# A change to a kernel

A Trainium2 kernel in raw Bass. Each change is traced through the code before it is run; then its result is given, and at the end why.

## The inputs

From the reference program:

~~~python
D_MODEL = 1024
BATCH = 1
SEQ = 256
DEPTH = 1
ATT_Q_HEADS = 8
ATT_KV_HEADS = 2
ATT_HEAD_DIM = 64
WINDOW = 128
ATT_BLOCK = 128
GLA_HEADS = 4
GLA_DK = 64
GLA_DV = 128
GLA_GATE_RANK = 16
GLA_GATE_NORMALIZER = 16.0
GLA_CHUNK = 64
N_EXPERTS = 32
TOP_K = 4
D_EXPERT = 1024
SWIGLU_LIMIT = 7.0
SWIGLU_ALPHA = 1.702
MOE_BLOCK = 128
NORM_EPS = 1e-6
ATT_WIDTH = ATT_Q_HEADS * ATT_HEAD_DIM
ATT_KV_WIDTH = ATT_KV_HEADS * ATT_HEAD_DIM
GLA_K_WIDTH = GLA_HEADS * GLA_DK
GLA_V_WIDTH = GLA_HEADS * GLA_DV
MIX_WIDTH = ATT_WIDTH + GLA_V_WIDTH
IN_SPLITS = (ATT_WIDTH, ATT_KV_WIDTH, ATT_KV_WIDTH, GLA_K_WIDTH, GLA_K_WIDTH, GLA_V_WIDTH, GLA_V_WIDTH, GLA_GATE_RANK)
IN_WIDTH = 2 * ATT_WIDTH + 2 * ATT_KV_WIDTH + 2 * GLA_K_WIDTH + 2 * GLA_V_WIDTH + GLA_GATE_RANK - ATT_WIDTH
HEAD_DIM = 64
D_MIX = D_MODEL
RG_WIDTH = 3 * D_MIX // 8
HG_WIDTH = 3 * D_MIX // 8
SC_WIDTH = D_MIX - RG_WIDTH - HG_WIDTH
RG_HEADS = RG_WIDTH // HEAD_DIM
HG_HEADS = HG_WIDTH // HEAD_DIM
def setup_inputs(seed=0):
    out = dict(first_inputs(seed))
    for name, value in second_inputs(seed + 1).items():
        if name != "x":
            out[name + "_2"] = value
    for name, value in third_inputs(seed + 2).items():
        if name != "x":
            out[name + "_3"] = value
    return out
def setup_inputs(seed=0):
    import zlib
    import numpy as np
    out = dict(_drawn_inputs(seed))
    spreads = {}
    factors = {'rg_b_r_2': 8.0, 'rg_b_i_2': 5.813}
    for name, (base, spread) in spreads.items():
        noise = np.random.default_rng([zlib.crc32(name.encode()), seed]).standard_normal(out[name].shape)
        drawn = base * np.exp(spread * noise) if base else spread * noise
        out[name] = __import__('jax').numpy.asarray(drawn.astype(out[name].dtype))
    for name, factor in factors.items():
        out[name] = (out[name] * factor).astype(out[name].dtype)
    return out
~~~

## The kernel

This version passes the check below. Parts that the changes do not touch are left out, as marked.

~~~python
from contextlib import ExitStack
import numpy as np
import concourse.bass as bass
from concourse import mybir
F32 = mybir.dt.float32
F32R = mybir.dt.float32r
I32 = mybir.dt.int32
ALU = mybir.AluOpType
ACT = mybir.ActivationFunctionType
AX = mybir.AxisListType
MUL, ADD, SUB, MAX, MIN = ALU.mult, ALU.add, ALU.subtract, ALU.max, ALU.min
T = 256
DM = 1024
KC = 8
SLOT = 2048
NSLOT = 4
NP = 3
CAP = 64
NE = 32
# ... lines 20 to 22 left out
NFF = 11
NEG = -1e30
ALPHA = 4 ** 0.25
# ... lines 26 to 31 stand in the diff
EARLY = ("tri", "swa1", "iota", "ids", "idcol", "keyrow", "keycol", "ranks", "capof", "r64", "r128", "r256", "b32", "pick2", "fold")
def const_arrays():
    f32 = np.float32
    c = {}
    c["ident"] = np.eye(128, dtype=f32)
# ... lines 37 to 101 left out
        self.sem, self.n, self.value, self.known, self.total = sem, 0, {}, None, 1
# ... lines 103 to 114 left out
class Plan:
    def __init__(self, nc, ctx, A, out):
        self.nc, self.ctx, self.A, self.out = nc, ctx, A, out
        self.counts, self.t, self.n_tiles = {}, {}, 0
        self.V, self.plist = {}, {}
        self.ps = [ctx.enter_context(nc.psum_tensor(f"bank{i}", [128, 512], F32)) for i in range(8)]
        self.loads, self.units, self.raws, self.first = [], [], {}, {}
# ... lines 122 to 128 left out
    def cc(self, name):
        tile, a, n = CONST_COLS[name]
        return self.t[tile][:, a:a + n]
# ... lines 132 to 136 left out
        self.drains, self.held, self.before, self.of = {}, {}, {}, {}
# ... lines 138 to 144 left out
    def up(self, name, *key, frees=None, by=1):
        sem = self.sem(name)
        c = self.counts[name]
        c.n += by
        if key:
            if key in c.value:
                raise ValueError(f"{name} {key} twice")
            c.value[key] = c.n
        if frees is not None:
            self.drains[frees] = (name, c.n)
        return sem, by
    def at(self, name, *key):
        sem = self.sem(name)
        if not key:
            return sem, self.counts[name].n
        known = self.counts[name].known
        return sem, (1 if known is None else known[key])
    def total(self, name):
        return self.sem(name), self.counts[name].total
    def mark(self, name, *key):
        self.sem(name)
        self.counts[name].value[key] = self.counts[name].n
    def mm(self, *key):
        return self.at("mm_done", *key)
    def act(self, *key):
        return self.at("act_done", *key)
    def dve(self, *key):
        return self.at("dve_done", *key)
    def pool(self, *key):
        return self.at("pool_done", *key)
    def MM(self, *key):
        return self.up("mm_done", *key)
    def ACT(self, *key, frees=None):
        return self.up("act_done", *key, frees=frees)
    def DVE(self, *key, frees=None):
        return self.up("dve_done", *key, frees=frees)
    def POOL(self, *key):
        return self.up("pool_done", *key)
    def bank(self, e, *key, hold=False):
        b = self.rotation.pop(0)
        if not hold:
            self.rotation.append(b)
        old, self.held[b] = self.held.get(b), key
        self.of[key] = b
        if old is not None and self.known_drain is not None:
            name, value = self.known_drain[old]
            e.wait_ge(self.sem(name), value)
        return self.ps[b]
    def release(self, *key):
        self.rotation.append(self.of[key])
    def got(self, *key):
        return self.ps[self.of[key]]
    def unit(self, name, src, a, b):
# ... lines 198 to 203 left out
    def slot(self, j):
        src, a, b, _, _ = self.loads[j]
        return self.t["ring"][0:src.shape[0], j % NSLOT, 0:a * b].rearrange("p (a b) -> p a b", a=a)
    def landed(self, j):
        return self.sem(f"landed{j % NSLOT}"), 16 * (j // NSLOT + 1)
    def raw_at(self, name):
        j = self.raws[name][1]
        return self.slot(j), self.landed(j)
    def border(self, name):
        self.raws[name] = (len(self.raws),)
    def past(self, engine, name):
        self.behind[engine] = self.raws[name][0] + 1
    def half(self, which, u):
        j, a, b, _ = self.units[u]
# ... lines 218 to 221 left out
    def lo_at(self, u):
        return self.sem("lo_done"), u + 1
    def used(self, u):
        return self.sem("unit_done"), u + 1
# ... lines 226 to 228 left out
        return 4 * p + 2 * max(0, p - 1) + c
# ... lines 230 to 236 stand in the diff
        return self.sem("expert_used"), m + 1
    def may_split(self, engine, u, upto):
        return u < min(upto, len(self.units)) and self.units[u][3] <= self.behind[engine]
def met(k, e, *name, of=("mm_done", "unit_done", "act_done", "dve_done", "pool_done")):
    for flag in of:
        e.wait_ge(*k.at(flag, "meet", *name))
def meet(k, e, own, *name):
    for flag in own:
        k.mark(flag, "meet", *name)
    met(k, e, *name)
PE_, ACT_, DVE_, POOL_ = ("mm_done", "unit_done"), ("act_done",), ("dve_done",), ("pool_done",)
def split_act(k, e, upto):
    while k.may_split("act", k.next_hi, upto):
# ... lines 250 to 252 left out
        e.wait_ge(*k.landed(j))
        if u >= NP:
            e.wait_ge(*k.used(u - NP))
# ... lines 256 to 262 left out
def loads_sp(k, e, begin, end):
    for j in range(begin, end):
        src, a, b, _, _ = k.loads[j]
        if j >= NSLOT:
            _, _, _, flag, key = k.loads[j - NSLOT]
# ... lines 268 to 297 left out
def unit_mm(k, e, bank, u, xhi, xlo, tok=(), parts=None):
    _, kk, n, _ = k.units[u]
# ... lines 300 to 327 left out
        for i, bank in enumerate(banks):
# ... lines 329 to 335 left out
def upper_act(k, e, nm, gain, bias, hi, n=KC, key="hi", frees=False):
    for c in range(n):
# ... lines 338 to 340 left out
        inc = k.ACT(nm, key, c, frees=(nm, "turn", c // 2) if frees else None)
# ... lines 342 to 347 left out
def value_dve(k, e, nm, gain, bias, c, *key):
    x, src = k.t["x"][:, c, :], k.got(nm, "turn", c // 2)[:, c % 2 * 256:(c % 2 + 1) * 256]
    inc = k.DVE(*key, frees=(nm, "turn", c // 2))
# ... lines 351 to 359 left out
            e.tensor_tensor(pair(lo, i), two(k.got(nm, "turn", i)[:, :]), pair(hi, i).bitcast(F32), SUB).then_inc(*k.DVE(nm, "lo", i, frees=(nm, "turn", i)))
# ... lines 361 to 395 left out
        e.tensor_scalar(quarter(t["unit"], b, h), quarter(t["xa"], b, h), mv[:, b, 1:2], None, MUL).then_inc(*k.DVE(nm, "unit", b, h))
# ... lines 397 to 416 left out
def chain_dve(k, e, nm, src, row, then, frees=None):
# ... lines 418 to 421 left out
        e.tensor_tensor(quarter(t["unit"], b, h), src(b, h), row[:, h * 512:(h + 1) * 512], MUL).then_inc(*k.DVE(frees=frees and frees(b, h)))
# ... lines 423 to 496 left out
    bank = k.bank(e, nm)
# ... lines 498 to 516 left out
        bank = k.bank(e, nm, c)
# ... lines 518 to 560 left out
def decay_dve(k, e, nm, q, kk, g, n, S, between=None):
# ... lines 562 to 565 left out
    for li in range(10):
        if li < 8:
            h = LEVELS[li + 1]
            nb, r, v = decay_views(k, nm, n, h)
            P, E = v(k.t[f"{nm}P{r}"]), v(k.t[f"{nm}E{(li + 1) % 2}"])
            e.wait_ge(*k.dve())
            e.tensor_tensor(E, P, P[:, :, h - 1:h].to_broadcast([128, nb, 2 * h]), SUB).then_inc(*k.DVE(nm, "E", li + 1))
        if 0 < li < 9:
            h, i = LEVELS[li], li % 2
            nb, r, v = decay_views(k, nm, n, h)
            E = v(k.t[f"{nm}E{i}"])
# ... lines 577 to 599 left out
def decay_act(k, e, nm, between=None):
    for li in range(9):
        if li < 8:
            E = k.t[f"{nm}E{(li + 1) % 2}"]
# ... lines 604 to 650 left out
def lay_params(k, g, names, early, ctx):
    rows, where = 0, []
# ... lines 653 to 656 left out
    PT = k.sb(f"PT{g}", [128, nt * 128], F32, ctx)
    PR = [k.sb(f"PR{g}_{i}", [128, 128], F32, early) for i in range(nt)]
    moves = []
    for name, n, r0 in where:
        ap = flat_param(k.A, name)
        k.V[name] = PT[:, r0:r0 + (n + 127) // 128]
        done = 0
        while done < n:
# ... lines 665 to 669 left out
            else:
                moves.append((PR[ti][pr:pr + 1, 0:n - done], ap[done:n].rearrange("(r c) -> r c", r=1)))
                done = n
    k.plist[g] = (PT, PR, moves)
# ... lines 674 to 681 left out
def params_pe(k, e, g):
    e.wait_ge(*k.total(f"params{g}"))
    for i, t in enumerate(k.plist[g][1]):
        e.transpose(k.bank(e, "params", g, i)[:, 0:128], t, k.cc("ident")).then_inc(*k.MM("params", g, i))
def params_dve(k, e, g):
    PT, PR, _ = k.plist[g]
    for i in range(len(PR)):
        e.wait_ge(*k.mm("params", g, i))
        e.tensor_copy(PT[:, i * 128:(i + 1) * 128], k.got("params", g, i)[:, 0:128]).then_inc(*k.DVE("params", g, i, frees=("params", g, i)))
    k.mark("dve_done", "params", g)
def start_act(k, e):
    A, t, n = k.A, k.t, 128
# ... lines 694 to 698 left out
    A, t, n = k.A, k.t, 128
# ... lines 700 to 730 left out
def ada_units(k, which):
    W = wview(k.A["w_ada"][0])
    for i in which:
        for h in range(2):
            k.raw(("ada", i, h), W[:, 4 * h:4 * h + 4, i * 512:(i + 1) * 512], 4, 512, "mm_done", "ada", i, h)
def ada_pe(k, e, i):
    bank = k.bank(e, "ada", i)
    for h in range(2):
        u, landed = k.raw_at(("ada", i, h))
# ... lines 740 to 743 left out
        t.then_inc(*k.MM("ada", i, h))
def flip_pe(k, e, i):
    row = k.t[f"row{i % 2}"]
    if i in ROW_TILES:
        bank = k.bank(e, "gate", i)
        e.wait_ge(*k.act("ada", i))
        e.matmul(bank[:, :], k.t["pick"], row).then_inc(*k.MM("flip", i))
        return
    e.wait_ge(*k.act("ada", i))
    for j in range(4):
        t = e.matmul(k.mod_bank[:, 4 * i + j:4 * i + j + 1], row[:, j * 128:(j + 1) * 128], k.t["pick"][:, 0:1])
    t.then_inc(*k.MM("flip", i))
def ada_act(k, e, i):
    if i >= 2:
        e.wait_ge(*k.mm("flip", i - 2))
    e.wait_ge(*k.mm("ada", i, 1))
    e.activation(k.t[f"row{i % 2}"], k.got("ada", i)[:, :], ACT.Copy).then_inc(*k.ACT("ada", i, frees=("ada", i)))
    k.past("act", ("ada", i, 1))
def gate_row_act(k, e, i):
    n, j = ROW_TILES[i]
# ... lines 764 to 785 stand in the diff
def first_pe(k, e):
    k.mod_bank = k.bank(e, "mod", hold=True)
    e.wait_ge(*k.total("ident_in"))
    e.wait_ge(*k.total("c_in"))
    e.transpose(k.bank(e, "c")[:, 0:KC], k.t["c"], k.cc("ident")[0:KC, 0:KC]).then_inc(*k.MM("c"))
    e.wait_ge(*k.dve("c"))
    for i in range(4):
        ada_pe(k, e, i)
        if i == 0:
            params_pe(k, e, 0)
# ... lines 796 to 800 left out
def first_act(k, e):
    e.wait_ge(*k.mm("c"))
    e.activation(k.t["sc"], k.got("c")[:, 0:KC], ACT.Tanh, scale=0.5).then_inc(*k.ACT("c"))
# ... lines 804 to 808 left out
def first_dve(k, e):
    t = k.t
    e.wait_ge(*k.act("c"))
    silu_dve(k, e, t["sc"], k.got("c")[:, 0:KC], t["sc"], 1.0)
    k.mark("dve_done", "c")
    k.drains[("c",)] = ("dve_done", k.counts["dve_done"].n)
    rms_dve(k, e, "pre1")
    params_dve(k, e, 0)
    e.wait_ge(*k.mm("flip", 3))
    e.tensor_tensor(t["mod"][:, 0:16], k.mod_bank[:, 0:16], k.V["b_ada"][:, 0:16], ADD).then_inc(*k.DVE())
    e.wait_ge(*k.dve())
    e.scalar_tensor_tensor(t["s1"], t["mod"][:, 8:16], 1.0, k.V["g_pre_mix"], ADD, MUL).then_inc(*k.DVE("mod", 0))
    k.past("dve", ("ada", 3, 1))
# ... lines 822 to 843 stand in the diff
def in_unit_pe(k, e, n):
    t, g = k.t, IN_ORDER[n]
    unit_mm(k, e, k.bank(e, "w_in", n), k.first["w_in"] + n, t["m_hi"], t["m_lo"], [j for j in range(2) if 2 * g + j in W_IN_TOK])
def in_unit_act(k, e, n):
# ... lines 848 to 850 left out
    e.wait_ge(*k.used(u))
    bank = k.got("w_in", n)
    inc = k.ACT("in", n, frees=None if g in (2, 7, 8) else ("w_in", n))
    if g == 3:
        e.activation(flat(t["gq"]), bank[:, :], ACT.Copy, scale=0.125).then_inc(*inc)
    elif g == 4:
        e.activation(flat(t["gk"]), bank[:, :], ACT.Copy).then_inc(*inc)
    elif g == 9:
        e.activation(t["ga"], bank[0:16, 0:256], ACT.Copy).then_inc(*inc)
    elif g in (5, 6):
        h = 2 * (g - 5)
        e.activation(t["gv"][:, :, h:h + 2, :].rearrange("p b j c -> p j b c"),
                     bank[:, :].rearrange("p (j b c) -> p j b c", j=2, b=2), ACT.Copy).then_inc(*inc)
    elif g in (7, 8):
# ... lines 865 to 878 left out
def keys_dve(k, e):
    e.wait_ge(*k.act("v"))
    bank = k.got("w_in", 5)
    for half in range(2):
        src = bank[64 - half * 64:128 - half * 64, 0:256]
        inc = k.DVE("keys", frees=("w_in", 5)) if half else k.DVE()
# ... lines 885 to 889 left out
def mixer_pe(k, e):
    t, u0 = k.t, k.first["w_in"]
    tick = Ticks(k, e, ada_next_pe)
# ... lines 893 to 896 left out
    bank = k.bank(e, "gla", "gate")
# ... lines 898 to 919 left out
    tick(1)
    in_unit_pe(k, e, 9)
    swa_values_pe(k, e, 0)
    spread_pe(k, e, "glan", t["rr"], t["pick"])
    tick(1)
    swa_turn_pe(k, e, 1)
    tick(1)
    swa_values_pe(k, e, 1)
# ... lines 928 to 934 stand in the diff
        return 64, 31, "e0", "P64"
# ... lines 936 to 951 left out
def gla_sums_dve(k, e):
# ... lines 953 to 956 left out
    e.wait_ge(*k.total("const_in"))
    e.wait_ge(*k.dve())
    for l in range(3):
        r, mid, _, P = gla_views(k, l)
# ... lines 961 to 966 left out
def gla_less_dve(k, e, l):
    r, mid, E, P = gla_views(k, l)
    v = lambda a: a.rearrange("p (n h) -> p n h", h=r)
    P, E = v(k.t["gla" + P]), v(k.t["gla" + E])
    e.wait_ge(*k.dve())
    e.tensor_tensor(E, P, P[:, :, mid:mid + 1].to_broadcast([128, 512 // r, r]), SUB).then_inc(*k.DVE("gla", "E", l))
def gla_exp_act(k, e, l):
    t = k.t
    r, mid, E, _ = gla_views(k, l)
# ... lines 976 to 984 left out
def gla_times_dve(k, e, l):
    t = k.t
    r, mid, E, _ = gla_views(k, l)
    Q, K_, E = t[f"glaqe{l % 2}"], t[f"glake{l % 2}"], t["gla" + E]
# ... lines 989 to 1001 left out
def gla_keep_dve(k, e, l):
    S = k.t["S"]
# ... lines 1004 to 1006 left out
    for c in range(2):
        e.wait_ge(*k.mm("gla", "score", l, c))
        for par in range(2):
            key = ("gla", "score", l, c, par)
            bank, h = k.got(*key), 2 * c + par
            inc = k.DVE("gla", "keep", l, c, par, frees=key)
# ... lines 1013 to 1023 left out
        bank = k.bank(e, "gla", "out", h0)
        for h in (h0, h0 + 1):
            decay_out(k, e, t["S"], h, lambda b, h=h: t["gv"][:, b, h, :], bank[:, (h - h0) * 256:(h - h0 + 1) * 256], "gla", "out", h)
def mixer_act(k, e):
    t = k.t
    tick = Ticks(k, e, ada_next_act)
# ... lines 1030 to 1059 left out
    tick(1)
# ... lines 1061 to 1065 left out
    tick(1)
    in_unit_act(k, e, 9)
    swa_parts_act(k, e, 0)
# ... lines 1069 to 1076 stand in the diff
        e.wait_ge(*k.dve("mixed", i))
# ... lines 1078 to 1084 stand in the diff
    splits_dve(k, e, 4)
    splits_dve(k, e, 5)
    e.wait_ge(*k.mm("gla", "gate"))
    for j in range(2):
        e.tensor_scalar(t["g"][:, j, :], k.got("gla", "gate")[:, j * 256:(j + 1) * 256], k.V["b_gla_gate"][:, j:j + 1], None, ADD) \
            .then_inc(*(k.DVE("gla", "z", frees=("gla", "gate")) if j else k.DVE()))
    gla_sums_dve(k, e)
    gla_times_dve(k, e, 0)
    k.past("dve", ("ada", 4, 1))
# ... lines 1094 to 1128 left out
    row_gate_dve(k, e, "g1", "g1_in", 5)
    swa_turn_dve(k, e, 2)
    swa_parts_dve(k, e, 1)
    e.wait_ge(*k.mm("flip", 9))
    e.tensor_tensor(t["mod"][:, 24:40], k.mod_bank[:, 24:40], k.V["b_ada"][:, 24:40], ADD).then_inc(*k.DVE(frees=("mod",)))
    e.wait_ge(*k.dve())
    e.scalar_tensor_tensor(t["s2"], t["mod"][:, 32:40], 1.0, k.V["g_pre_ffn"], ADD, MUL).then_inc(*k.DVE())
    for i in (2, 3):
# ... lines 1137 to 1145 stand in the diff
def row_gate_dve(k, e, n, sem, last):
    g, rows = k.t[n], k.t["scrap"]
    e.wait_ge(*k.total(sem))
    e.wait_ge(*k.act("grow", last))
    e.tensor_tensor(g, g, rows[:, 0, :], ADD).then_inc(*k.DVE())
    e.wait_ge(*k.dve())
    e.tensor_tensor(g, g, rows[:, 1, :], MUL).then_inc(*k.DVE(n, "done"))
# ... lines 1153 to 1169 left out
        g, cc = gs[a // 2], a % 2
# ... lines 1171 to 1187 left out
def swa_exp_act(k, e, x):
# ... lines 1189 to 1192 left out
    for i in range(2 * w):
        par, a = divmod(i, w)
        inc = k.ACT(frees=("swa", "s", x, par)) if a == w - 1 else k.ACT()
        e.activation(t[f"sap{x % 2}"][:, i * nk:(i + 1) * nk], k.got("swa", "s", x, par)[:, a * nk:(a + 1) * nk], ACT.Exp,
                     bias=t[f"smx{x}"][:, i:i + 1], accum_out=t[f"ssm{x}"][:, i:i + 1]).then_inc(*inc)
# ... lines 1198 to 1209 left out
    e.tensor_tensor(k.t[f"sdg{x}"], over(k.cc("ident"), w), along(k.t[f"ssm{x}"][:, 0:w], 128), MUL).then_inc(*k.POOL("swa", "d", x))
# ... lines 1211 to 1214 left out
        bank = k.bank(e, "swa", "t", x, par)
# ... lines 1216 to 1233 left out
    bank = k.bank(e, "swa", "pv", x)
# ... lines 1235 to 1246 left out
def swa_parts_act(k, e, x):
    hi, src = swa_places(k, "m_hi", x)
    e.wait_ge(*k.used(k.first["w_in"] + 9))
    e.wait_ge(*k.mm("swa", "pv", x))
    e.activation(hi, src, ACT.Copy).then_inc(*k.ACT("swa", "hi", x))
def swa_parts_dve(k, e, x):
    hi, src = swa_places(k, "m_hi", x)
    lo, _ = swa_places(k, "m_lo", x)
    e.wait_ge(*k.act("swa", "hi", x))
    e.tensor_tensor(lo, src, hi.bitcast(F32), SUB).then_inc(*k.DVE("swa", "lo", x, frees=("swa", "pv", x)))
def mixer_out_pe(k, e):
    t = k.t
    acc = acc_banks(k, e, "w_out")
# ... lines 1260 to 1269 stand in the diff
    return lambda b, h: k.used(u) if b + h == 2 else k.mm(nm, "acc", b, h)
def mixer_out_act(k, e):
# ... lines 1272 to 1285 stand in the diff
            e.wait_ge(*k.mm("pre2", "turn", c // 2))
        value_dve(k, e, "pre2", t["s2"], t["mod"][:, 24:32], c, "pre2", "out", c)
def lay_start(k):
    with ExitStack() as c:
        k.sb("expert", [128, NEXP, 2 * SLOT], F32, c)
    k.sb("ring", [128, NSLOT, SLOT])
    k.sb("hi", [128, NP, SLOT], F32R)
    k.sb("lo", [128, NP, SLOT], F32R)
# ... lines 1294 to 1319 left out
    sb("sc", 128, KC), sb("c", KC, 128), sb("mod", 128, 48)
    for n in ("s1", "s2"):
        sb(n, 128, KC)
    sb("g1", 128, DM), sb("g2", 128, DM)
# ... lines 1324 to 1334 left out
def lay_mixer(k, c):
# ... lines 1336 to 1342 left out
    sb("S", 128, 4, 3, 128), sb("og", 128, 4, 256)
# ... lines 1344 to 1350 left out
    for i in range(2):
        k.t[f"glaqe{i}"], k.t[f"glake{i}"] = og[:, i * 512:(i + 1) * 512], k.t["g2"][:, i * 512:(i + 1) * 512]
# ... lines 1353 to 1360 left out
    W = wview(k.A["w_in"][0])
# ... lines 1362 to 1370 stand in the diff
UPS = [1 if slim else 2 for slim in SLIM]
OF = [[n for n, (q, _) in enumerate(GROUPS) if q == p] for p in range(NE)]
# ... lines 1373 to 1378 stand in the diff
        else:
            e.wait_ge(*k.dve("pre2", "out", c))
        q = 32 * (c % 4)
        m = e.matmul(bank[q:q + 32, 0:256], t["wr"][:, c, :], t["x"][:, c, :], start=c < 4, stop=c >= 4, skip_group_check=True)
    m.then_inc(*k.MM("logits4"))
    bank = k.bank(e, "logits")
    e.wait_ge(*k.act("logits4"))
    for b in range(2):
# ... lines 1387 to 1392 stand in the diff
    e.matmul(bank[:, 0:NE], tri, mask[:, 0, :])
# ... lines 1394 to 1396 left out
        e.matmul(bank[:, 2 * NE:3 * NE], one, mask[:, b, :], start=b == 0, stop=b == 1)
# ... lines 1398 to 1403 stand in the diff
    e.wait_ge(*k.dve("perm"))
# ... lines 1405 to 1410 stand in the diff
    if c == 0:
        bank = k.bank(e, "gT")
        e.wait_ge(*k.dve("gates"))
        for b in range(2):
            e.transpose(bank[0:NE, b * 128:(b + 1) * 128], t["gates"][:, b, :], k.cc("ident"))
        for b in range(2):
            m = e.transpose(bank[0:NE, (2 + b) * 128:(3 + b) * 128], t["posm"][:, b, :], k.cc("ident"))
        m.then_inc(*k.MM("gT"))
    elif c == 1:
        e.wait_ge(*k.act("gT"))
        e.wait_ge(*k.dve("caps"))
        bank = k.bank(e, "perm")
# ... lines 1423 to 1428 stand in the diff
                e.matmul(k.bank(e, "b2", b, hf)[:, :], t["gT"][:, b * 128:(b + 1) * 128], t["b2"][:, hf * 512:(hf + 1) * 512]).then_inc(*k.MM("b2", b, hf))
def route_act(k, e):
    t = k.t
    e.wait_ge(*k.mm("logits4"))
    e.activation(t["parts"], k.got("logits4")[:, 0:256], ACT.Copy).then_inc(*k.ACT("logits4", frees=("logits4",)))
# ... lines 1434 to 1445 stand in the diff
            e.activation(t["acc"][:, b, hf * 512:(hf + 1) * 512], k.got("b2", b, hf)[:, :], ACT.Copy).then_inc(*k.ACT("b2", b, hf, frees=("b2", b, hf)))
# ... lines 1447 to 1452 stand in the diff
    for b in range(2):
# ... lines 1454 to 1457 left out
    e.tensor_tensor(gates, L, t["best"][:, :, 0:1].to_broadcast([128, 2, NE]), SUB).then_inc(*k.DVE("gates", "less"))
# ... lines 1459 to 1468 left out
    bank = k.got("places")
# ... lines 1470 to 1504 left out
    bank = k.got("perm")[:, :].rearrange("p (i e) -> p i e", i=16)
# ... lines 1506 to 1531 left out
    bank = k.bank(e, "xs", n)
# ... lines 1533 to 1545 left out
    bank = k.bank(e, "xg", n)
# ... lines 1547 to 1551 left out
    bank = k.bank(e, "G", n)
# ... lines 1553 to 1594 left out
def bias_pe(k, e, p, banks):
    t = k.t
    for n in OF[p]:
        if SLIM[n]:
            for q in range(4):
                rows = slice(q % 2 * NE, (q % 2 + 1) * NE)
# ... lines 1601 to 1603 left out
        for j in range(2):
            rows = slice(j * NE, (j + 1) * NE)
# ... lines 1606 to 1617 left out
        bank = k.got("up", n, j)
        e.tensor_scalar(t[f"sx{j}"], bank[:, 0:512:2], 7.0, None, MIN).then_inc(*k.DVE("gate", "x", n, j))
        e.tensor_scalar(a[:, j * 256:(j + 1) * 256], bank[:, 1:512:2], 7.0, -7.0, MIN, MAX).then_inc(*k.DVE(frees=("up", n, j)))
# ... lines 1621 to 1623 left out
        e.scalar_tensor_tensor(t[f"sx{j}"], t[f"sh{j}"], 1.0, t[f"sx{j}"], ADD, MUL).then_inc(*k.DVE("gate", "half", n, j))
        e.wait_ge(*k.dve())
        e.scalar_tensor_tensor(o, o, 1.0, t[f"sx{j}"], ADD, MUL).then_inc(*(k.DVE("gate", n) if j == UPS[n] - 1 else k.DVE()))
def gate_act(k, e, n):
    for j in range(UPS[n]):
        before = [m for m in range(n) if UPS[m] > j]
# ... lines 1630 to 1634 left out
    bank = k.bank(e, "aT", n)
# ... lines 1636 to 1667 left out
def scatter_pe(k, e, n):
    t = k.t
    e.wait_ge(*k.act("Y", n))
    if SLIM[n]:
        for q in range(4):
            bank, rows = k.bank(e, "back", n, q), slice(q * 32, (q + 1) * 32)
# ... lines 1674 to 1699 left out
def experts_pe(k, e):
    for p in range(NE + 1):
        if p < NE:
            ups = {n: [k.bank(e, "up", n, j, hold=True) for j in range(UPS[n])] for n in OF[p]}
        for c in range(KC):
            if p < NE:
# ... lines 1706 to 1711 stand in the diff
            elif c == 3 and p >= 2:
                for n in OF[p - 2]:
                    scatter_pe(k, e, n)
            elif c == 4 and p + 1 < NE:
# ... lines 1716 to 1719 left out
            elif c == 6 and p + 1 < NE:
# ... lines 1721 to 1734 left out
    past = over_count(k, e)
    for n in OF[NE - 1]:
        scatter_pe(k, e, n)
    for flag in PE_:
        k.mark(flag, "meet", "experts")
    return past
def experts_act(k, e):
# ... lines 1742 to 1759 left out
    past = over_count(k, e)
    met(k, e, "experts", of=PE_)
    return past
def experts_dve(k, e):
# ... lines 1764 to 1769 left out
    for p in range(NE + 1):
        if p + 1 < NE:
            for n in OF[p + 1]:
                mark_dve(k, e, n)
# ... lines 1774 to 1779 stand in the diff
    past = over_count(k, e)
    for n in OF[NE - 1]:
# ... lines 1782 to 1790 stand in the diff
            e.wait_ge(*k.dve("idx"))
        if 1 <= p < NE:
            expert[p] = e.value_load(k.t["idx"][0:1, p:p + 1], min_val=0, max_val=NE - 1)
        if p < NE:
            W = k.A["w_mlp1"][0, expert[p]].rearrange("(c p r) n -> p c (r n)", p=128, r=2)
            for c in range(4):
# ... lines 1797 to 1802 stand in the diff
            for i in range(2):
# ... lines 1804 to 1809 stand in the diff
    return e.value_load(k.t["count"][0:1, 0:1], min_val=0, max_val=T)
def overflow_sp(k, e):
# ... lines 1812 to 1814 left out
    e.wait_ge(*k.expert_free(NE * 6 - 1))
    with e.If(e.value_load(t["count"][0:1, 0:1], min_val=0, max_val=T) >= 1):
        for x in range(NE):
            W1, W2 = wview(k.A["w_mlp1"][0, x]), wview(k.A["w_mlp2"][0, x])
            for h in range(4):
                if x or h:
                    e.wait_ge(*(k.at("slow_mm_done", x, "up", h - 1) if h else k.at("slow_mm_done", x - 1, "down", 1)))
                e.dma_start(wt, W1[:, :, h * 512:(h + 1) * 512]).then_inc(*k.up("slow_in", x, "up", h, by=16))
            for hf in range(2):
                e.wait_ge(*(k.at("slow_mm_done", x, "down", 0) if hf else k.at("slow_mm_done", x, "up", 3)))
                e.dma_start(wt, W2[:, :, hf * 512:(hf + 1) * 512]).then_inc(*k.up("slow_in", x, "down", hf, by=16))
        e.wait_ge(*k.at("slow_mm_done", NE - 1, "down", 1))
# ... lines 1827 to 1867 left out
def overflow_dve(k, e, past):
    t, b1T = k.t, k.t["b1T"]
    with e.If(past >= 1):
# ... lines 1871 to 1877 left out
        for x in range(NE):
            for h in range(4):
                for j in range(2):
# ... lines 1881 to 1884 left out
                    e.wait_ge(*k.at("slow_dve_done"))
                    e.tensor_tensor(t["s_x"], bank[:, 0:256], b1T[:, c:c + 1, x].to_broadcast([128, 256]), ADD).then_inc(*k.up("slow_dve_done"))
                    e.tensor_tensor(out, bank[:, 256:512], b1T[:, c + 1:c + 2, x].to_broadcast([128, 256]), ADD).then_inc(*k.up("slow_dve_done"))
                    e.wait_ge(*k.at("slow_dve_done"))
                    e.tensor_scalar(t["s_x"], t["s_x"], 7.0, None, MIN).then_inc(*k.up("slow_dve_done", x, h, j, "x"))
                    e.tensor_scalar(out, out, 7.0, -7.0, MIN, MAX).then_inc(*k.up("slow_dve_done"))
                    e.wait_ge(*k.at("slow_act_done", x, h, j))
                    e.wait_ge(*k.at("slow_dve_done"))
                    e.scalar_tensor_tensor(t["s_x"], t["s_th"], 1.0, t["s_x"], ADD, MUL).then_inc(*k.up("slow_dve_done"))
                    e.wait_ge(*k.at("slow_dve_done"))
                    e.scalar_tensor_tensor(out, out, 1.0, t["s_x"], ADD, MUL).then_inc(*k.up("slow_dve_done", x, h, j))
            for hf in range(2):
                for b in range(2):
                    av = t["acc"][:, b, hf * 512:(hf + 1) * 512]
                    e.wait_ge(*k.at("slow_mm_done", x, "down", hf, b))
                    e.scalar_tensor_tensor(av, k.ps[2 + b][:, :], t["gov"][:, b, x:x + 1], av, MUL, ADD).then_inc(*k.up("slow_dve_done", x, "down", hf, b))
        e.wait_ge(*k.at("slow_dve_done", NE - 1, "down", 1, 1))
    met(k, e, "experts", of=PE_)
    k.past("dve", "overflow")
    e.wait_ge(*k.dve())
def moe_out_act(k, e):
    acc = k.t["acc"]
# ... lines 1907 to 1912 stand in the diff
    k.last_dense, k.last_load = len(k.units) - 1, len(k.loads)
    k.border("overflow")
    k.wide = k.t["expert"][:, NSLOT // 2, :].rearrange("p (k n) -> p k n", k=KC)
    with ExitStack() as ci:
        bi = lambda name, *sh: k.sb(name, sh, F32, ci)
        bi("htok", 128, 2, DM)
# ... lines 1919 to 1956 left out
def normed_dve(k, e, nm, chunks):
    y, gain = k.t["y2"], k.V["mix_out_gain_2"]
# ... lines 1959 to 1982 left out
        bank = k.bank(e, "hg", "out", c)
# ... lines 1984 to 2017 left out
    for n, bd, _, _ in RG:
# ... lines 2019 to 2189 left out
        for n, bd, o, _ in RG:
# ... lines 2191 to 2209 left out
        e.tensor_tensor(y[:, 6:8, :], y[:, 6:8, :], z[:, 18:20, :], MUL).then_inc(*k.DVE("sc", "y"))
# ... lines 2211 to 2256 left out
def conv_ffn_act(k, e):
# ... lines 2258 to 2260 left out
    done = sums_done(k, "ple_proj", 0)
# ... lines 2262 to 2290 left out
    done = sums_done(k, "ple_gate")
# ... lines 2292 to 2298 left out
def conv_ffn_dve(k, e):
# ... lines 2300 to 2324 left out
    done = sums_done(k, "cf", k.cf_down[NFF - 1] - k.first["cf"])
# ... lines 2326 to 2331 left out
    xa, unit = t["xa"], t["unit"]
# ... lines 2333 to 2356 left out
    A = k.A
# ... lines 2358 to 2393 left out
def norm_act(k, e, nm, ln):
    t, mv = k.t, k.t["moments"]
    gain, bias = k.V[ln + "_g_3"], k.V[ln + "_b_3"]
# ... lines 2397 to 2426 left out
def norm_dve(k, e, nm, ln, u, scale):
    t, mv = k.t, k.t["moments"]
    gain, bias = k.V[ln + "_g_3"], k.V[ln + "_b_3"]
# ... lines 2430 to 2440 left out
        e.tensor_scalar(t["unit"][:, 1, cols], t["xa"][:, 1, cols], mv[:, 1, 0:1], mv[:, 1, 1:2], SUB, MUL).then_inc(*k.DVE(nm, "unit", 1, h))
# ... lines 2442 to 2451 left out
        e.scalar_tensor_tensor(t["unit"][:, b, :], t["xa"][:, b, :], mv[:, b, 0:1], t["rows"][:, 0, :], SUB, MUL).then_inc(*k.DVE())
# ... lines 2453 to 2456 left out
        e.scalar_tensor_tensor(t["unit"][:, b, :], t["unit"][:, b, :], mv[:, b, 1:2], t["rows"][:, 1, :], MUL, ADD).then_inc(*k.DVE("out", b))
# ... lines 2458 to 2481 left out
    e.tensor_scalar(t["rows"], t["rows"], ALPHA, None, MUL).then_inc(*k.POOL())
# ... lines 2483 to 2543 left out
    e.tensor_scalar(t["rows"][:, 0, :], t["rows"][:, 0, :], ALPHA, None, MUL).then_inc(*k.POOL())
# ... lines 2545 to 2572 left out
        bank = k.bank(e, "gm", "mix", i)
# ... lines 2574 to 2626 left out
        e.activation(v, v, ACT.Identity, bias=mv[:, 0, 2:3], scale=mv[:, 0, 1:2]).then_inc(*k.ACT("gm", "unit", i))
# ... lines 2628 to 2674 left out
        o, u, bank = t[f"tmp{i % 2}"], t[f"gel{i % 4}"], k.got("gm", "mix", i)
# ... lines 2676 to 2765 left out
        bank = k.got("nsa", g)
        if g in k.ropes:
            rope_act(k, e, g)
        elif g in (7, 9):
# ... lines 2770 to 2794 left out
        elif g in k.ropes:
# ... lines 2796 to 2830 left out
        bank = k.bank(e, "cmp", nm, h)
# ... lines 2832 to 2845 left out
    t, bank = k.t, k.bank(e, "cmp", "k", "out")
# ... lines 2847 to 2865 left out
    t, bank = k.t, k.bank(e, "cmp", "v", "out")
# ... lines 2867 to 2872 left out
    bank = k.got("cmp", "v", "out")[0:60, 0:256].rearrange("p (g d) -> p g d", g=4)
# ... lines 2874 to 2886 left out
def short_dve(k, e, n, step):
# ... lines 2888 to 2901 left out
    gate = t["gt"][:, n, :].rearrange("p (h b) -> p h b", b=3)[:, :, 0]
# ... lines 2903 to 2915 left out
    bank = k.bank(e, "short", "turn", n)
# ... lines 2917 to 2923 left out
def job_scores_pe(k, e, x):
# ... lines 2925 to 2927 left out
    for cc in range(2):
# ... lines 2929 to 2933 left out
    for par in range(2):
        late = banks[par][:, :].rearrange("p (a k) -> p a k", k=nk)[:, :, n * 128:nk]
# ... lines 2936 to 2943 left out
def job_exp_act(k, e, x):
# ... lines 2945 to 2948 left out
    for par in range(2):
        e.wait_ge(*k.dve("att", "max", x, par))
        for a in range(w):
            i = par * w + a
            e.activation(t[f"ap{x % 3}"][:, i * nk:(i + 1) * nk], k.got("att", "s", x, par)[:, a * nk:(a + 1) * nk], ACT.Exp,
                         bias=t[f"amx{x % 4}"][:, i:i + 1], accum_out=t[f"asm{x % 4}"][:, i:i + 1]) \
# ... lines 2955 to 2978 left out
        bank = k.bank(e, "att", "t", x, par)
# ... lines 2980 to 2998 left out
        bank = k.bank(e, "att", "o", n, g, hold=True)
        e.wait_ge(*k.act("short", "turn", n))
        e.wait_ge(*k.dve("cmp", "v"))
        for cc in range(2):
            e.matmul(bank[:, cc * 128:(cc + 1) * 128], t["vcm"][:, g, 2 * cc:2 * cc + 2, :].rearrange("p a d -> p (a d)"), t[f"spT{n}"][:, g * 128:(g + 1) * 128],
                     start=cc == 0, stop=False, skip_group_check=True)
    bank = k.got("att", "o", n, g)
# ... lines 3006 to 3008 left out
        src, b, cc = (0, i % 2, i // 2) if n else (i // 2, 0, i % 2)
# ... lines 3010 to 3088 left out
    A = k.A
    k.sb("rows", [128, 2, DM], F32, ctx), k.sb("stats", [128, 2, 2, 6], F32, ctx)
# ... lines 3091 to 3105 left out
    A = k.A
# ... lines 3107 to 3127 left out
    A = k.A
# ... lines 3129 to 3196 left out
def program_dve(k, e):
# ... lines 3198 to 3215 left out
    nsa_dve(k, e)
    ffn3_dve(k, e, "l1_ffn2")
# ... lines 3218 to 3224 stand in the diff
        meet(k, e, POOL_, n)
    first_residual_pool(k, e)
    gmlp_pool(k, e)
    meet(k, e, POOL_, "gm")
# ... lines 3229 to 3231 left out
    meet(k, e, POOL_, "nsa_in")
    nsa_pool(k, e)
    residual_pool(k, e, "l1_ffn2", "nsa", "l1_ln2")
# ... lines 3235 to 3241 stand in the diff
    out_sp(k, e)
def program(nc, A, out):
    ctx = ExitStack()
    with ctx:
# ... lines 3246 to 3261 left out
        def _(eng):
            program_pe(k, eng)
        @block.scalar
        def _(eng):
            program_act(k, eng)
        @block.vector
        def _(eng):
            program_dve(k, eng)
        @block.gpsimd
        def _(eng):
            program_pool(k, eng)
        @block.sync
        def _(eng):
            program_sp(k, eng)
def declare(nc, inputs):
    arrays, A = {}, {}
# ... lines 3278 to 3280 left out
        A[name] = nc.dram_tensor("in_" + name, a.shape, mybir.dt.from_np(a.dtype), kind="ExternalInput").ap()
# ... lines 3282 to 3291 left out
~~~

## The check

Each version is built for the chip and then run in the instruction-level simulator with its race detector on. The run must end, and the outputs must be finite and agree with the reference within bounds. A version can fail by a data race, a semaphore race, a deadlock, NaN or inf, wrong values, a read of memory that it has not written, or a refusal by the build. The simulator fills memory that was never written with NaN and refuses most reads of bytes that still belong to an earlier tile. The race detector takes semaphore waits and drains, with what follows from them, as order. Queue order serves between TensorE's matmuls and transposes, except in the row-tile case below; on another engine it does not order a compute instruction's write after an earlier compute instruction's read, whatever the distance. It also counts as data races, when nothing orders them, two engines on one PSUM bank and 32-partition quadrant, reads included; two matmuls from different row tiles of one tiling mode into one bank and quadrant; and two Pool instructions in which different Q7 cores both read or both write the same 16 partitions, the cores being counted from each operand's start partition. A wait on an engine's compute instruction covers its earlier compute instructions. Most reads of SBUF or PSUM bytes last written under another tensor's name are refused, padding included.

## Change 1, to the kernel above

~~~diff
--- before.py
+++ after.py
@@ -26,6 +26,7 @@
 LEVELS = (0, 1, 2, 4, 8, 16, 32, 64, 128)
 EPS = 1e-6
 NEXP = 5
+SLOTS = (3, 2, 4, 1, 0)
 BY_RANK = [*WIDE, *(p for p in range(1, NE) if p not in WIDE + THIN), *THIN, 0]
 RANKS = [BY_RANK.index(p) for p in range(NE)]
 CAPS = [2 * CAP if p in WIDE else THIN_CAP if p in THIN else CAP for p in range(NE)]
@@ -230,7 +231,7 @@
     def down_load(self, p, i):
         return (self.up_load(p + 1, 4) if p < NE - 1 else 6 * NE - 2) + i
     def expert_slot(self, m):
-        return self.t["expert"][:, m % NEXP, :]
+        return self.t["expert"][:, SLOTS[m % NEXP], :]
     def expert_landed(self, m):
         return self.sem(f"expert_in{m % NEXP}"), 16 * (m // NEXP + 1)
     def expert_free(self, m):
@@ -764,22 +765,55 @@
     e.wait_ge(*k.mm("flip", i))
     e.activation(k.t[n][:, j * 512:(j + 1) * 512], k.got("gate", i)[:, :], ACT.Copy).then_inc(*k.ACT("grow", i, frees=("gate", i)))
 ROW_TILES = {4: ("g1", 0), 5: ("g1", 1), 10: ("g2", 0), 11: ("g2", 1)}
+LATE = (10, 11)
+def late_row(k, i):
+    n, j = ROW_TILES[i]
+    return k.t[n][:, j * 512:(j + 1) * 512]
+def late_ada_pe(k, e, i, h):
+    if h == 0:
+        k.bank(e, "ada", i, hold=True)
+    u, landed = k.raw_at(("ada", i, h))
+    e.wait_ge(*landed)
+    for q in range(4):
+        c = 4 * h + q
+        t = e.matmul(k.got("ada", i)[32 * q:32 * q + 32, :], k.t["sc"][:, c:c + 1].to_broadcast([128, 32]), u[:, q, :], start=h == 0, stop=h == 1, skip_group_check=True)
+    t.then_inc(*k.MM("ada", i, h))
+    if h == 1:
+        k.release("ada", i)
+def late_row_act(k, e, i):
+    e.wait_ge(*k.mm("ada", i, 1))
+    e.activation(late_row(k, i), k.got("ada", i)[:, :], ACT.Copy).then_inc(*k.ACT("ada", i, frees=("ada", i)))
+    k.past("act", ("ada", i, 1))
+def late_flip_pe(k, e, i):
+    bank = k.bank(e, "gate", i)
+    e.wait_ge(*k.act("ada", i))
+    e.matmul(bank[:, :], k.t["pick"], late_row(k, i)).then_inc(*k.MM("flip", i))
+def late_gate_pool(k, e):
+    g, bias, gain = k.t["g2"], k.t["unit"][:, 1, :], k.t["g1"]
+    e.wait_ge(*k.mm("pre2", "turn", 3))
+    for out, row in ((bias, k.A["b_ada"][0][5 * DM:6 * DM]), (gain, k.A["g_post_ffn"][0])):
+        e.dma_start(out, row.partition_broadcast(128)).then_inc(*k.up("g2_in", by=16))
+    e.wait_ge(*k.total("g2_in"))
+    e.wait_ge(*k.act("grow", LATE[-1]))
+    e.tensor_tensor(g, g, bias, ADD).then_inc(*k.POOL())
+    e.wait_ge(*k.pool())
+    e.tensor_tensor(g, g, gain, MUL).then_inc(*k.POOL("g2", "done"))
 class Ticks:
     def __init__(self, k, e, step):
         self.k, self.e, self.step, self.next = k, e, step, 4
     def __call__(self, n):
-        for _ in range(min(n, 13 - self.next)):
+        for _ in range(min(n, LATE[0] + 1 - self.next)):
             self.step(self.k, self.e, self.next)
             self.next += 1
 def ada_next_pe(k, e, i):
     if i == 4:
         e.wait_ge(*k.dve("mod", 0))
-    if i < 12:
+    if i < LATE[0]:
         ada_pe(k, e, i)
     if i > 4:
         flip_pe(k, e, i - 1)
 def ada_next_act(k, e, i):
-    if i < 12:
+    if i < LATE[0]:
         ada_act(k, e, i)
     if i - 1 in ROW_TILES:
         gate_row_act(k, e, i - 1)
@@ -822,22 +856,25 @@
     split_dve(k, e, k.first["w_in"] + 1)
     e.wait_ge(*k.dve())
 def turned_pe(k, e):
-    e.wait_ge(*k.total("b1_in"))
-    e.wait_ge(*k.total("small_in"))
     bank = k.bank(e, "b1T")
     for j in range(8):
         for par in range(2):
             a = (2 * j + par) * NE
             t = e.transpose(bank[:, a:a + NE], k.t["b1"][0:NE, j * 256 + par:(j + 1) * 256:2], k.cc("ident")[0:NE, 0:NE])
     t.then_inc(*k.MM("b1T"))
+    bank = k.bank(e, "late params")
     for g in (1, 2):
-        params_pe(k, e, g)
+        e.wait_ge(*k.total(f"params{g}"))
+        for i, rows in enumerate(k.plist[g][1]):
+            t = e.transpose(bank[:, (2 * g - 2 + i) * 128:(2 * g - 1 + i) * 128], rows, k.cc("ident"))
+    t.then_inc(*k.MM("late params"))
 def turned_dve(k, e):
-    e.wait_ge(*k.total("small_in"))
     e.wait_ge(*k.mm("b1T"))
     e.tensor_copy(flat(k.t["b1T"]), k.got("b1T")[:, :]).then_inc(*k.DVE(frees=("b1T",)))
+    e.wait_ge(*k.mm("late params"))
     for g in (1, 2):
-        params_dve(k, e, g)
+        inc = k.DVE("params", g, frees=("late params",) if g == 2 else None)
+        e.tensor_copy(k.plist[g][0], k.got("late params")[:, (g - 1) * 256:g * 256]).then_inc(*inc)
 IN_ORDER = (3, 4, 9, 0, 1, 2, 5, 6, 7, 8)
 W_IN_TOK = (5, 10, 11, 12, 13)
 OUT_ORDER = (0, 2, 3, 1)
@@ -928,7 +965,6 @@
     swa_turn_pe(k, e, 2)
     tick(1)
     swa_values_pe(k, e, 2)
-    tick(2)
     k.release("mod")
 def gla_views(k, l):
     if l == 0:
@@ -1069,8 +1105,6 @@
     tick(1)
     swa_turn_act(k, e, 1)
     tick(1)
-    e.wait_ge(*k.dve("g1", "done"))
-    gate_rows_act(k, e, "g2_in", 5 * DM, "g_post_ffn")
     swa_parts_act(k, e, 1)
     swa_turn_act(k, e, 2)
     for i in (2, 3):
@@ -1078,7 +1112,6 @@
         e.activation(pair(t["m_hi"], i), pair(t["o"], i), ACT.Copy).then_inc(*k.ACT("mixed", "hi", i))
     tick(1)
     swa_parts_act(k, e, 2)
-    tick(2)
 def mixer_dve(k, e):
     t = k.t
     lower_dve(k, e, "pre1", t["s1"], t["mod"][:, 0:8], t["m_hi"], t["m_lo"])
@@ -1137,9 +1170,8 @@
         e.wait_ge(*k.act("mixed", "hi", i))
         e.tensor_tensor(pair(t["m_lo"], i), pair(t["o"], i), pair(t["m_hi"], i).bitcast(F32), SUB).then_inc(*k.DVE("mixed", "lo", i))
     swa_parts_dve(k, e, 2)
-    k.past("dve", ("ada", 11, 1))
+    k.past("dve", ("ada", 9, 1))
     split_dve(k, e, k.first["w_out"] + 2)
-    row_gate_dve(k, e, "g2", "g2_in", 11)
 def gate_rows_act(k, e, sem, at, gain):
     for i, row in enumerate((k.A["b_ada"][0][at:at + DM], k.A[gain][0])):
         e.dma_start(k.t["scrap"][:, i, :], row.partition_broadcast(128)).then_inc(*k.up(sem, by=16))
@@ -1260,10 +1292,11 @@
     for n, i in enumerate(OUT_ORDER):
         e.wait_ge(*(k.dve("swa", "lo", i + 1) if i < 2 else k.dve("mixed", "lo", i)))
         rows_pe(k, e, "w_out", acc, k.first["w_out"] + n, pair(t["m_hi"], i), pair(t["m_lo"], i), n == 0, n == 3)
-        if n == 1:
-            turned_pe(k, e)
     acc_free(k, "w_out")
-    meet(k, e, PE_, "post1")
+    for flag in PE_:
+        k.mark(flag, "meet", "post1")
+    late_ada_pe(k, e, 10, 0)
+    met(k, e, "post1")
     turn_rows_pe(k, e, "pre2", done=k.dve)
 def sums_done(k, nm, last=3):
     u = k.first[nm] + last
@@ -1272,14 +1305,13 @@
     t = k.t
     for g in range(4):
         split_act(k, e, k.first["w_out"] + g + 3)
-    e.wait_ge(*k.dve("g2", "done"))
+    e.wait_ge(*k.dve("g1", "done"))
     chain_act(k, e, "post1", lambda b, h: k.got("w_out", "acc", b, h)[:, :], sums_done(k, "w_out"), "pre2")
     upper_act(k, e, "pre2", t["s2"], t["mod"][:, 24:32], t["x"], 4, "out", True)
 def mixer_out_dve(k, e):
     t = k.t
     for g in range(4):
         split_dve(k, e, k.first["w_out"] + g + 3)
-    turned_dve(k, e)
     chain_dve(k, e, "post1", lambda b, h: k.got("w_out", "acc", b, h)[:, :], t["g1"], "pre2", lambda b, h: ("w_out", "acc", b, h))
     for c in range(4, KC):
         if c % 2 == 0:
@@ -1362,9 +1394,10 @@
     for n, g in enumerate(IN_ORDER):
         k.unit("w_in", W[:, :, g * 256:min(2320, (g + 1) * 256)], KC, min(256, 2320 - g * 256))
         if n >= 6:
-            ada_units(k, range(n - 2, n - 1) if n < 9 else range(7, 12))
+            ada_units(k, range(n - 2, n - 1) if n < 9 else range(7, LATE[0]))
     for i in OUT_ORDER:
         k.unit("w_out", wview(k.A["w_out"][0])[:, 2 * i:2 * i + 2, :], 2, DM)
+    ada_units(k, LATE)
 GROUPS = [(p, s) for p in range(NE) for s in range(2 if p in WIDE else 1)]
 SLIM = [p in THIN for p, _ in GROUPS]
 COLS = [256 if slim else 512 for slim in SLIM]
@@ -1373,6 +1406,8 @@
 def route_pe(k, e):
     t = k.t
     bank = k.bank(e, "logits4")
+    e.wait_ge(*k.total("small_in"))
+    e.wait_ge(*k.total("b1_in"))
     for c in range(KC):
         if c < 4:
             e.wait_ge(*k.act("pre2", "out", c))
@@ -1387,6 +1422,7 @@
         m = e.matmul(bank[:, b * NE:(b + 1) * NE], t["parts"][:, b * 128:(b + 1) * 128], k.cc("fold"))
     m.then_inc(*k.MM("logits"))
     to_tok_pe(k, e, "htok", t["x"])
+    late_ada_pe(k, e, 10, 1)
     bank, tri, one = k.bank(e, "places"), k.cc("tri"), t["one1"]
     mask = t["mask2"][:, :, 0:NE]
     e.wait_ge(*k.dve("mask"))
@@ -1398,6 +1434,7 @@
     for b in range(2):
         m = e.matmul(bank[0:2 * NE, 3 * NE:3 * NE + 1], t["mask2"][:, b, :], one[:, 0:1], start=b == 0, stop=b == 1)
     m.then_inc(*k.MM("places"))
+    late_ada_pe(k, e, 11, 0)
     e.wait_ge(*k.act("htok", 1, 1))
     for n in OF[0]:
         select_x_pe(k, e, n)
@@ -1405,6 +1442,7 @@
     e.matmul(k.bank(e, "idx")[0:1, 0:NE], k.cc("idcol")[0:NE, :], t["perm"][0:NE, :]).then_inc(*k.MM("idx"))
     for n in OF[0]:
         turn_x_pe(k, e, n)
+    late_ada_pe(k, e, 11, 1)
 def route_rest_pe(k, e, c):
     t, one = k.t, k.t["one1"]
     perm = t["perm"][0:NE, :]
@@ -1423,6 +1461,9 @@
         for i in range(4):
             e.matmul(bank[:, i * NE:(i + 1) * NE], t["gT"][:, i * 128:(i + 1) * 128], perm)
         e.matmul(bank[:, 4 * NE:5 * NE], one[0:NE, :], t["caps"]).then_inc(*k.MM("perm"))
+    elif c == 2:
+        for i in LATE:
+            late_flip_pe(k, e, i)
     elif c == 3:
         for b in range(2):
             for hf in range(2):
@@ -1434,12 +1475,16 @@
     to_tok_act(k, e, "htok", t["htok"])
     e.wait_ge(*k.dve("gates", "less"))
     e.activation(t["gates"], t["gates"], ACT.Exp).then_inc(*k.ACT("gates"))
+    late_row_act(k, e, 10)
     for n in OF[0]:
         select_x_act(k, e, n)
     for n in OF[0]:
         turn_x_act(k, e, n)
+    late_row_act(k, e, 11)
     e.wait_ge(*k.mm("gT"))
     e.activation(t["gT"], k.got("gT")[0:NE, :], ACT.Copy).then_inc(*k.ACT("gT", frees=("gT",)))
+    for i in LATE:
+        gate_row_act(k, e, i)
     for b in range(2):
         for hf in range(2):
             e.wait_ge(*k.mm("b2", b, hf))
@@ -1447,6 +1492,7 @@
 def route_dve(k, e):
     t = k.t
     L, mask, gates, st = t["L"], t["mask2"][:, :, 0:NE], t["gates"], t["st"]
+    e.wait_ge(*k.total("small_in"))
     e.wait_ge(*k.mm("logits"))
     e.tensor_tensor(L, k.got("logits")[:, 0:2 * NE].rearrange("p (b e) -> p b e", b=2), over(t["br"], 2), ADD).then_inc(*k.DVE(frees=("logits",)))
     e.wait_ge(*k.dve())
@@ -1706,6 +1752,8 @@
                 up_pe(k, e, p, c, ups)
             if p == 0:
                 route_rest_pe(k, e, c)
+            if p == 4 and c == 5:
+                turned_pe(k, e)
             if c == 1 and p >= 1:
                 for n in OF[p - 1]:
                     turn_a_pe(k, e, n)
@@ -1774,6 +1822,8 @@
         if p >= 2:
             for n in OF[p - 2]:
                 scatter_dve(k, e, n)
+        if p == 4:
+            turned_dve(k, e)
         if p < NE:
             for n in OF[p]:
                 gate_dve(k, e, n)
@@ -1782,9 +1832,16 @@
         scatter_dve(k, e, n, "acc")
     k.mark("dve_done", "meet", "experts")
     return past
+def dense_left(k, e, s):
+    if s < NSLOT // 2:
+        for j in range(k.last_load - NSLOT, k.last_load):
+            if j % NSLOT // 2 == s:
+                _, _, _, flag, key = k.loads[j]
+                e.wait_ge(*(k.lo_at(key) if flag == "lo_done" else k.at(flag, *key)))
+        return
+    halves = [(2 * s - NSLOT + i) % NP for i in range(2)]
+    e.wait_ge(*k.used(max(u for u in range(k.last_dense + 1) if u % NP in halves)))
 def experts_sp(k, e):
-    e.wait_ge(*k.lo_at(k.last_dense))
-    e.wait_ge(*k.used(k.last_dense))
     expert = [0] * NE
     for p in range(NE + 1):
         if p == 1:
@@ -1797,6 +1854,8 @@
                 m = k.up_load(p, c)
                 if m >= NEXP:
                     e.wait_ge(*k.expert_free(m - NEXP))
+                else:
+                    dense_left(k, e, SLOTS[m])
                 e.dma_start(k.expert_slot(m), W[:, c, :]).then_inc(k.sem(f"expert_in{m % NEXP}"), 16)
         if p >= 1:
             W = k.A["w_mlp2"][0, expert[p - 1]].rearrange("(i p r) n -> p i (r n)", p=128, r=4)
@@ -1804,6 +1863,8 @@
                 m = k.down_load(p - 1, i)
                 if m >= NEXP:
                     e.wait_ge(*k.expert_free(m - NEXP))
+                else:
+                    dense_left(k, e, SLOTS[m])
                 e.dma_start(k.expert_slot(m), W[:, i, :]).then_inc(k.sem(f"expert_in{m % NEXP}"), 16)
 def over_count(k, e):
     e.wait_ge(*k.dve("count"))
@@ -1907,6 +1968,7 @@
     chain_act(k, e, "post2", lambda b, h: quarter(acc, b, h), lambda b, h: k.dve("acc", b, h), "mix2")
 def moe_out_dve(k, e):
     acc = k.t["acc"]
+    e.wait_ge(*k.pool("g2", "done"))
     chain_dve(k, e, "post2", lambda b, h: quarter(acc, b, h), k.t["g2"], "mix2")
 def lay_moe(k, c):
     k.sb("acc", [128, 2, DM], F32, c)
@@ -3218,7 +3280,9 @@
     last_norm_dve(k, e, "l1_ffn2", last["l1_ffn2"], 0.5)
 def program_pool(k, e):
     start_pool(k, e)
-    for n in ("post1", "experts", "post2"):
+    meet(k, e, POOL_, "post1")
+    late_gate_pool(k, e)
+    for n in ("experts", "post2"):
         meet(k, e, POOL_, n)
     decay_pool(k, e, "hg", k.t["hS"])
     for n in ("mix2", "fin2"):
@@ -3235,7 +3299,7 @@
 def program_sp(k, e):
     loads_sp(k, e, 0, k.last_load)
     experts_sp(k, e)
-    e.wait_ge(*k.expert_free(max(m for m in range(6 * NE) if 2 * (m % NEXP) < NSLOT)))
+    e.wait_ge(*k.expert_free(max(m for m in range(6 * NE) if 2 * SLOTS[m % NEXP] < NSLOT)))
     loads_sp(k, e, k.last_load, k.last_load + NSLOT)
     overflow_sp(k, e)
     loads_sp(k, e, k.last_load + NSLOT, len(k.loads))
~~~

### Trace

1. The diff in order.
- `SLOTS = (3, 2, 4, 1, 0)`: expert load m goes to slot `SLOTS[m % NEXP]` of `expert`; semaphores `expert_in{m % NEXP}` unchanged.
- `late_*`: modulation tiles 10 and 11 move to the end of `mixer_out_pe` and to routing, with new held banks, rows in `g2`, flips on PE, copies on ACT, and a Pool epilogue using `unit[:, 1, :]` and `g1`.
- `Ticks`, `ada_next_*`: stop at tile 9 and flip 9.
- `turned_pe/dve`: parameter groups 1 and 2 share one bank "late params"; moved to p == 4; the `small_in`/`b1_in` waits go to `route_pe`/`route_dve`.
- Mixer functions: `tick(2)`, the g2 row gate and its waits removed.
- `ada_units(k, LATE)` after the w_out units.
- `experts_sp`: two global waits replaced by `dense_left` per slot; the closing `expert_free` wait and the Pool program altered.

2. Overlay arithmetic. `expert` is 5 x 4096 words, opened and closed before `ring` (4 x 2048), `hi` and `lo` (3 x 2048 each): 8192 + 6144 + 6144 = 20480, the same size. Slot 0 is ring 0-1, slot 1 ring 2-3, slot 2 hi 0-1, slot 3 hi 2 and lo 0, slot 4 lo 1-2. For s = 2, 3, 4, `halves` gives {0,1}, {2,0}, {1,2}. These match. `used` of the largest such u covers earlier ones, PE counting upward, and a half's product readers have then finished with both hi and lo.

3. Ring slots. The last four loads are ("ada",10,0), (10,1), (11,0), (11,1). For s = 0 or 1, `dense_left` takes the two loads with `j % NSLOT // 2 == s` and waits on their `mm_done` keys. Older loads in those ring slots were consumed before `loads_sp` issued the newer ones, through its `loads[j - NSLOT]` wait. Loads m = 0..3 use slots 3, 2, 4, 1; m = 4, first up chunk of p = 1, uses slot 0. Could the wait at m = 3 hang the first expert? Its latest possible condition is the matmul of (11,1), which ends `route_pe`, before `experts_pe`. Nothing in `route_pe` needs expert weights, so SP proceeds.

4. Refilling after the experts. Slots 0 and 1 belong to m % 5 = 4 and 3, and `2 * SLOTS[m % NEXP] < NSLOT` selects just these. Largest m suffices since `expert_used` rises in order. `overflow_sp` then waits for the final expert load.

5. Late accumulation. For q = 0..3 the output is `[32*q:32*q+32, :]`, K = 128 and M = 32: four column tiles in four quadrants. h = 0 has `start=True`, clearing each quadrant's bits; h = 1 adds. Can another group clear these bits between? `hold=True` keeps the bank out of `rotation` until `release`, so no. Different quadrants of one bank are independent by the Trainium skill's PSUM page. ACT reads after `k.mm("ada", i, 1)`, which sits on the last matmul.

6. Tile counts. `Ticks` runs 4..10; step 10 does flip 9 only. The old cap needed nine steps; removing a final `tick(2)` leaves at least seven, if the old total reached nine. `mixer_dve` waits for flip 9 before columns 24:40 of `mod_bank`, and `release("mod")` follows. The w_out units are registered after raw (9,1), so `k.past("dve", ("ada", 9, 1))` unlocks them; `ada_act` does that for ACT.

7. `g2` as row storage. During the mixer `glake` lives in `g2`. `late_row_act` waits for a matmul issued after all the scores on TensorE, which completes in order, so old readers are done. Flip 10 reads the half, then `gate_row_act` waits for the flip before overwriting it. Same name `g2`, so no stale-name read.

8. Order in routing. PE: htok, (10,1), places, (11,0), select, turn, (11,1); c = 0 gT, c = 1 waits `act("gT")`, c = 2 flips, c = 3 b2. ACT: logits4, htok, gates, row 10, select, turn, row 11, gT, gate copies, b2. Row 10 waits on nothing later on PE; row 11 precedes gT, and (11,1) precedes c = 0. The gate copies need c = 2, which PE reaches after gT. A cycle through bank reuse? The ada 10 bank is appended at the tail, and its drain needs only (10,1) and the gates step, which needs the logits. No cycle.

9. `late_gate_pool`. The DMAs overwrite `g1` and `unit[:, 1, :]`. The last readers of `g1` before the DMAs are the post1 chain on DVE; those of `unit[:, 1, :]` end with the pre2 turns. `e.wait_ge(*k.mm("pre2", "turn", 3))` is the last of the four turns and itself follows the DVE chain through `done=k.dve`. Both DMAs increase `g2_in` to 32 and Pool waits for that total; then `act("grow", 11)`, covering grow 10. The dependent multiply follows `k.pool()`. All operands are SBUF, legal for Pool. `moe_out_dve` waits `pool("g2", "done")` before reading `g2` or rewriting `unit`. Whether any routing tile is a view of `unit` or `g1` lies in left-out layout lines.

10. Removed waits. `mixer_out_act` waited for `g2 done`, which protected `scrap` from overwriting; of the gate rows `scrap` now holds only those for g1, and `g1 done` replaces it. `small_in` precedes `wr` on PE and `br` on DVE; `b1_in` precedes PE's use of b1. Does ACT need either directly? No printed ACT line reads those tiles.

11. `turned_pe` at p = 4, c = 5. DVE at p = 4 has the marks of OF[5] first, then scatter of OF[2], whose PE part is at c = 3, then `turned_dve`, then the gate of p = 4, whose up matmuls finish at c = 7, with the bias behind them. No cycle. Bank columns run 0..511 for two tiles per group; the `[:, (g-1)*256:g*256]` copy needs exactly two tiles each, and the count is in left-out lines. `PR` is on `early`; the close of that stack is not printed. The `EARLY` list holds "tri", "fold" and "idcol", which `route_pe` reads, which fits a lifetime reaching the experts without proving it. `b1T` is first read in the overflow, later.

12. `mixer_out_pe` marks post1 before `late_ada_pe(10, 0)`, so PE's own counts in that meeting are reached already. Its bank wait can at most name a drain by the post1 chain, which needs only finished w_out sums.

13. Weighing. No printed line gives a failure. The riskiest new access is the Pool DMA into `g1` and `unit[:, 1, :]`, closed by the wait on `mm("pre2", "turn", 3)`; next is the per-slot expert load, closed by `dense_left`. Unprinted lifetimes of `PR` and `unit` remain the doubt. The forecast is that the version will pass.

Verdict before the run: it passes the check (chance of passing: 75 in 100).

### Result

The version passed the check. It also gave the right result on a Trainium2 chip.

## Why change 1 passed

A near version failed with a data race:

~~~text
RaceCondition: Single-core race (core 0)
READ(wr_31) without proper synchronization with prior op WRITE(wr_31) that updates small_in to 64, but this READ only waited on small_in >= 0. The prior op is SDMA packets on SWDGE queue 0 (qPoolDynamic) engines 0,1,2,3,4,5,6,7,8,9,10,11,12,13,14,15 (#37 on engine 0).
Prior Instruction I-32160 :  PL DMACopy wait:S[mm_done]>=67 out=[dt.float32@wr_31_set:[[256, 128], [32, 8], [1, 32]]] in=[dt.float32@in_w_router_set:[[32, 128], [4096, 8], [1, 32]]] queue=qPoolDynamic mode=Copy oob_is_err=True cce_op=AluOpType.bypass single_packet=False ant_dge_precooked=False  update:S[small_in]+=16
[cut]
~~~

From that version to this one:

~~~diff
--- before.py
+++ after.py
@@ -857,6 +857,4 @@
     e.wait_ge(*k.dve())
 def turned_pe(k, e):
-    e.wait_ge(*k.total("b1_in"))
-    e.wait_ge(*k.total("small_in"))
     bank = k.bank(e, "b1T")
     for j in range(8):
@@ -872,5 +870,4 @@
     t.then_inc(*k.MM("late params"))
 def turned_dve(k, e):
-    e.wait_ge(*k.total("small_in"))
     e.wait_ge(*k.mm("b1T"))
     e.tensor_copy(flat(k.t["b1T"]), k.got("b1T")[:, :]).then_inc(*k.DVE(frees=("b1T",)))
@@ -1410,4 +1407,6 @@
     t = k.t
     bank = k.bank(e, "logits4")
+    e.wait_ge(*k.total("small_in"))
+    e.wait_ge(*k.total("b1_in"))
     for c in range(KC):
         if c < 4:
@@ -1494,4 +1493,5 @@
     t = k.t
     L, mask, gates, st = t["L"], t["mask2"][:, :, 0:NE], t["gates"], t["st"]
+    e.wait_ge(*k.total("small_in"))
     e.wait_ge(*k.mm("logits"))
     e.tensor_tensor(L, k.got("logits")[:, 0:2 * NE].rearrange("p (b e) -> p b e", b=2), over(t["br"], 2), ADD).then_inc(*k.DVE(frees=("logits",)))
~~~

The place most easily broken is the move of `turned_pe` from `mixer_out_pe` to `p == 4` in `experts_pe`. Its head held `e.wait_ge(*k.total("small_in"))`, which in the kernel before the change ran ahead of `route_pe` and so covered the read of `t["wr"]` there, although `turned_pe` itself reads `b1`, `ident` and the parameter rows, and not `wr`.

The near version kept that wait inside the moved function. Its message shows the result: `WRITE(wr_31)`, the Pool DMA on qPoolDynamic that raises `small_in` to 64, and a `READ(wr_31)` that "only waited on small_in >= 0". The message cuts off the reading instruction; it is likely the matmul in `route_pe` that takes `t["wr"][:, c, :]`, which that version issues before the p = 4 wait.

This version puts `e.wait_ge(*k.total("small_in"))` in `route_pe` ahead of that loop. The deciding rule comes from the code and the message, and the Trainium skill's DMA page agrees: only the full completion increment shows that data has landed, so the reader has to be ordered behind it, by that wait or by what follows from another, on every path.

The late copies, the slot order and the Pool epilogue raised no complaint in the simulator, and the chip gave the right result.

The trace in hindsight. The forecast was right. Step 10 decided it: it named the waits removed with the moved block and where they now stand, `small_in` ahead of `wr` on PE and `br` on DVE.

Steps 6 (total of ticks), 9 (views of `unit` or `g1`), 11 (two tiles per group, the lifetime of `PR`) and 12 (which drain the bank wait names) rested on left-out lines. The pass settles these for the simulator, and the chip run gave the right result with them. Step 13 ranked the Pool DMA and the per-slot expert load as the main risks, and left out the moved `small_in` wait.

To carry over. When a block that opens with DMA waits is moved later, list every tile those semaphores cover and check that each earlier reader, even one outside the block, is still ordered behind those DMAs before its first read, by its own wait or by what follows from another engine's wait.
